# A change to a kernel

A Trainium2 kernel in Tile. Each change is traced through the code before it is run; then its result is given, and at the end why.

## The inputs

From the reference program:

~~~python
D_MODEL = 1024
BATCH = 1
SEQ = 256
DEPTH = 2
D_FF = 2816
A_GROUPS = 4
A_GROUP_DIM = 128
A_WIDTH = A_GROUPS * A_GROUP_DIM
SGU_CHUNK = 128
B_HEADS = 8
HEAD_DIM = 64
B_WIDTH = B_HEADS * HEAD_DIM
MIX_WIDTH = A_WIDTH + B_WIDTH
IN_WIDTH = 2 * A_WIDTH + 3 * B_WIDTH
DILATED_BRANCHES = ((128, 1), (512, 4), (2048, 16))
HALF_STEPS = 64
ATT_BLOCK = 64
ROPE_THETA = 10000.0
POOL_WINDOWS = (2, 4, 8, 16)
POOL_GROUP_DIM = D_MODEL // len(POOL_WINDOWS)
N_EVEN = (DEPTH + 1) // 2
N_ODD = DEPTH // 2
RMS_EPS = 1e-6
NEG_BIG = -1e30
kernel_name = 'hybrid_sgu_dilated_pool_encoder'
_drawn_inputs = setup_inputs
def setup_inputs(seed: int = 0) -> dict:
    key = jax.random.key(seed)
    ks = jax.random.split(key, 20)
    def nrm(k, shape, sc):
        return jax.random.normal(k, shape, jnp.float32) * sc
    def gain(k, shape):
        return 1.0 + 0.02 * jax.random.normal(k, shape, jnp.float32)
    return {
        'x': nrm(ks[0], (BATCH, SEQ, D_MODEL), 1.0),
        'ffn1_norm': gain(ks[1], (DEPTH, D_MODEL)),
        'ffn1_w_gate': nrm(ks[2], (DEPTH, D_MODEL, D_FF), D_MODEL ** -0.5),
        'ffn1_w_up': nrm(ks[3], (DEPTH, D_MODEL, D_FF), D_MODEL ** -0.5),
        'ffn1_w_down': nrm(ks[4], (DEPTH, D_FF, D_MODEL), D_FF ** -0.5),
        'mix_norm': gain(ks[5], (DEPTH, D_MODEL)),
        'even_w_in': nrm(ks[6], (N_EVEN, D_MODEL, IN_WIDTH), D_MODEL ** -0.5),
        'sgu_norm': gain(ks[7], (N_EVEN, A_GROUPS, A_GROUP_DIM)),
        'sgu_w_spatial': nrm(ks[8], (N_EVEN, A_GROUPS, SGU_CHUNK, SGU_CHUNK), SGU_CHUNK ** -0.5),
        'sgu_b_spatial': 1.0 + 0.1 * jax.random.normal(ks[9], (N_EVEN, A_GROUPS, SGU_CHUNK), jnp.float32),
        'attn_q_norm': gain(ks[10], (N_EVEN, HEAD_DIM)),
        'attn_k_norm': gain(ks[11], (N_EVEN, HEAD_DIM)),
        'even_w_out': nrm(ks[12], (N_EVEN, MIX_WIDTH, D_MODEL), MIX_WIDTH ** -0.5),
        'pool_w_group': nrm(ks[13], (N_ODD, len(POOL_WINDOWS), POOL_GROUP_DIM, POOL_GROUP_DIM), POOL_GROUP_DIM ** -0.5),
        'pool_scale': gain(ks[14], (N_ODD, D_MODEL)),
        'ffn2_norm': gain(ks[15], (DEPTH, D_MODEL)),
        'ffn2_w_gate': nrm(ks[16], (DEPTH, D_MODEL, D_FF), D_MODEL ** -0.5),
        'ffn2_w_up': nrm(ks[17], (DEPTH, D_MODEL, D_FF), D_MODEL ** -0.5),
        'ffn2_w_down': nrm(ks[18], (DEPTH, D_FF, D_MODEL), D_FF ** -0.5),
    }
def setup_inputs(seed=0):
    import zlib
    import numpy as np
    out = dict(_drawn_inputs(seed))
    spreads = {}
    factors = {'ffn1_norm': 4.648,
     'mix_norm': 2.925,
     'sgu_norm': 7.097,
     'attn_q_norm': 8.0,
     'attn_k_norm': 8.0,
     'pool_scale': 5.034,
     'ffn2_norm': 6.144}
    for name, (base, spread) in spreads.items():
        noise = np.random.default_rng([zlib.crc32(name.encode()), seed]).standard_normal(out[name].shape)
        drawn = base * np.exp(spread * noise) if base else spread * noise
        out[name] = __import__('jax').numpy.asarray(drawn.astype(out[name].dtype))
    for name, factor in factors.items():
        out[name] = (out[name] * factor).astype(out[name].dtype)
    return out
~~~

## The kernel

This version passes the check below.

~~~python
import math
from contextlib import ExitStack
import concourse.bass as bass
import concourse.tile as tile
from concourse import mybir
from concourse._compat import with_exitstack
F32 = mybir.dt.float32
F32R = mybir.dt.float32r
AF = mybir.ActivationFunctionType
OP = mybir.AluOpType
AX = mybir.AxisListType
P = 128
D = 1024
S = 256
FF = 2816
KD = D // P
KF = FF // P
NT = S // P
HEADS = 8
HD = 64
GROUPS = 4
EPS = 1e-6
BRANCHES = ((128, 1), (512, 4), (2048, 16))
HALF_STEPS = 64
WINDOWS = (2, 4, 8, 16)
CT = 16
STEP = 4
PC = CT // STEP
RAW = 3
NB = 4
WARM = 20
KM = 5
EXTRA_AT = 2 * 33 + 33 + 14 + 1
V_NORM = 0
V_POOL = 48
V_SGU = 56
V_N = 60
class Weights:
    def __init__(self, nc, pools, src, extra, extra_at):
        self.nc = nc
        self.raw_pool, self.w_pool = pools
        self.src = src
        self.n = src.shape[0]
        self.extra, self.extra_at = extra, extra_at
        self.raw, self.parts = {}, {}
        self.dma = self.hi = self.lo = self.pos = 0
        self.tasks, self.after = {}, {}
        self.paused = False
    def load(self, cuts=(0, CT)):
        c = self.dma
        if c >= self.n:
            return
        t = self.raw_pool.tile([P, CT * P], F32, name="raw")
        if c == self.extra_at:
            self.extra_at = None
            self.nc.sync.dma_start(t, self.extra)
            self.extra = t
            return
        for i, j in zip(cuts, cuts[1:]):
            self.nc.sync.dma_start(t[:, i * P:j * P], self.src[c, :, i * P:j * P])
        self.raw[c] = t
        self.dma += 1
    def split_hi(self, cuts=1):
        c, q = divmod(self.hi, PC)
        h = self.w_pool.tile([P, STEP * P], F32R, name="wh")
        self.parts[self.hi] = h, self.w_pool.tile([P, STEP * P], F32R, name="wl")
        raw = self.raw[c][:, q * STEP * P:(q + 1) * STEP * P]
        w = STEP * P // cuts
        for i in range(cuts):
            self.nc.scalar.activation(h[:, i * w:(i + 1) * w], raw[:, i * w:(i + 1) * w], AF.Copy)
        self.hi += 1
    def split_lo(self, cuts=1):
        c, q = divmod(self.lo, PC)
        h, l = self.parts[self.lo]
        raw = self.raw[c][:, q * STEP * P:(q + 1) * STEP * P]
        w = STEP * P // cuts
        for i in range(cuts):
            s = slice(i * w, (i + 1) * w)
            self.nc.vector.tensor_sub(l[:, s], raw[:, s], h[:, s].bitcast(F32))
        self.lo += 1
        if q == PC - 1:
            del self.raw[c]
            self.load()
    def pump(self, n):
        limit = min(self.pos // STEP + NB * PC - 1, self.n * PC)
        for _ in range(n):
            if self.hi < limit and self.hi // PC in self.raw:
                self.split_hi()
            if self.lo < min(self.hi, limit - 1) or self.lo < self.hi == self.n * PC:
                self.split_lo()
    @property
    def step(self):
        return self.pos // STEP
    def at(self, step, *tasks):
        self.tasks.setdefault(step, []).extend(tasks)
    def boundary(self):
        for f in self.tasks.pop(self.step, []):
            f()
        if not self.paused:
            self.pump(2 if self.step % 2 and self.step > 12 else 1)
        for f in self.after.pop(self.step, []):
            f()
    def take(self, n=1):
        if self.pos % STEP == 0:
            self.boundary()
        c, o = divmod(self.pos, STEP)
        assert o + n <= STEP
        while self.lo * STEP < self.pos + n:
            if self.hi == self.lo:
                self.split_hi()
            self.split_lo()
        self.pos += n
        wh, wl = self.parts.pop(c) if o + n == STEP else self.parts[c]
        return wh[:, o * P:(o + n) * P], wl[:, o * P:(o + n) * P]
@with_exitstack
def tile_encoder(ctx: ExitStack, tc: tile.TileContext, x, w, vecs, qk_gain, w_sp, b_sp, rope, mask, pool_op, eye, out):
    nc = tc.nc
    cst = ctx.enter_context(tc.tile_pool(name="cst", bufs=1))
    raw_pool = ctx.enter_context(tc.tile_pool(name="raw_pool", bufs=RAW))
    w_pool = ctx.enter_context(tc.tile_pool(name="w_pool", bufs=NB * PC))
    act = ctx.enter_context(tc.tile_pool(name="act", bufs=1))
    tmp = ctx.enter_context(tc.tile_pool(name="tmp", bufs=2))
    t2k = ctx.enter_context(tc.tile_pool(name="t2k", bufs=8))
    psum_a = ctx.enter_context(tc.tile_pool(name="psum_a", bufs=4, space=bass.MemoryType.PSUM))
    psum_b = ctx.enter_context(tc.tile_pool(name="psum_b", bufs=4, space=bass.MemoryType.PSUM))
    ctx.enter_context(tc.manual_schedule())
    W = Weights(nc, (raw_pool, w_pool), w, pool_op, EXTRA_AT)
    def bank():
        return psum_a.tile([P, 512], F32, name="bank")
    def bank2():
        return psum_b.tile([P, 512], F32, name="bank2")
    def f32(ap):
        return ap.bitcast(F32)
    vec = cst.tile([P, V_N], F32, name="vec")
    X = cst.tile([P, KD, S], F32, name="X")
    nc.sync.dma_start(vec, vecs)
    t0 = raw_pool.tile([P, CT * P], F32, name="raw")
    W.raw[0] = t0
    W.dma = 1
    for i in range(4):
        nc.sync.dma_start(X[:, 2 * i:2 * i + 2], x[:, 2 * i:2 * i + 2])
        nc.sync.dma_start(t0[:, i * 512:(i + 1) * 512], w[0, :, i * 512:(i + 1) * 512])
    W.load((0, 8, 16))
    W.load()
    ident = cst.tile([P, P], F32, name="ident")
    maskn = cst.tile([P, NT, S], F32, name="maskn")
    trig = cst.tile([P, 2, NT, HD], F32, name="trig")
    gain = cst.tile([P, 2, HD], F32, name="gain")
    wsp = cst.tile([P, GROUPS, P], F32, name="wsp")
    bsp = cst.tile([P, GROUPS, P], F32, name="bsp")
    nc.sync.dma_start(ident, eye)
    def mixer_loads():
        nc.sync.dma_start(maskn, mask)
        nc.sync.dma_start(trig, rope)
        nc.sync.dma_start(gain, bass.AP(tensor=qk_gain.tensor, offset=qk_gain.offset, ap=[[0, P], [HD, 2], [1, HD]]))
        nc.sync.dma_start(wsp, w_sp)
        nc.sync.dma_start(bsp, bass.AP(tensor=b_sp.tensor, offset=b_sp.offset, ap=[[0, P], [P, GROUPS], [1, P]]))
    W.at(40, mixer_loads)
    ones = cst.tile([P, 1], F32, name="ones")
    nc.gpsimd.memset(ones, 1.0)
    warm = cst.tile([P, S], F32R, name="warm")
    zero = cst.tile([P, S], F32, name="zero")
    nc.vector.memset(zero, 0.0)
    nc.scalar.activation(warm, zero, AF.Copy)
    ps = bank2()
    for _ in range(WARM):
        nc.tensor.matmul(ps[:, :S], lhsT=warm[:, :P], rhs=warm, start=True, stop=True)
    mhalf = cst.tile([P, 16], F32, name="mhalf")
    nc.gpsimd.memset(mhalf, -0.5)
    tab = cst.tile([P, 2, 2, NT, HD], F32, name="tab")
    def rope_tables():
        h = HD // 2
        for j, f in ((0, -1.0), (1, 8.0)):
            g = gain[:, j, :]
            for t in range(NT):
                for what, dst, src in ((0, slice(0, HD), slice(0, HD)), (1, slice(0, h), slice(h, HD)),
                                       (1, slice(h, HD), slice(0, h))):
                    nc.vector.scalar_tensor_tensor(tab[:, j, what, t, dst], trig[:, what, t, dst], f, g[:, src],
                                                   op0=OP.mult, op1=OP.mult)
    class Norm:
        def __init__(self, index):
            self.g = V_NORM + KD * index
            self.hl = act.tile([P, KD, 2, S], F32R, name="x2")
            self.h, self.l = self.hl[:, :, 0], self.hl[:, :, 1]
            self.acc = tmp.tile([P, S], F32, name="acc")
        def high(self, k):
            nc.scalar.activation(self.h[:, k], X[:, k], AF.Copy, scale=vec[:, self.g + k:self.g + k + 1])
        def low(self, k):
            nc.vector.scalar_tensor_tensor(self.l[:, k], X[:, k], vec[:, self.g + k:self.g + k + 1], f32(self.h[:, k]),
                                           op0=OP.mult, op1=OP.subtract)
        def split(self, k):
            self.high(k)
            self.low(k)
        def square(self, k, eng):
            sq = self.acc if k == 0 else tmp.tile([P, S], F32, name="sq")
            nc.scalar.activation(sq, X[:, k], AF.Square)
            if k:
                eng.tensor_tensor(self.acc, self.acc, sq, op=OP.add)
        def add(self, k, eng=nc.vector):
            self.split(k)
            self.square(k, eng)
        def columns(self):
            ps = bank2()
            for t in range(NT):
                nc.tensor.matmul(ps[:, t:t + 1], lhsT=self.acc[:, t * P:(t + 1) * P], rhs=ones, start=True, stop=True)
            v = tmp.tile([P, NT], F32, name="v")
            nc.vector.tensor_scalar(v, ps[:, :NT], 1.0 / D, EPS, op0=OP.mult, op1=OP.add)
            self.col = rsqrt(v, NT)()
        def rows(self, half=None):
            ps = bank2()
            for t in range(NT):
                nc.tensor.matmul(ps[:, t * P:(t + 1) * P], lhsT=self.col[:, t:t + 1].to_broadcast([P, P]), rhs=ident,
                                 start=True, stop=True)
            self.row = tmp.tile([P, S], F32, name="row")
            nc.scalar.activation(self.row, ps[:, :S], AF.Copy)
            if half:
                self.half = tmp.tile([P, S], F32, name="half")
                nc.scalar.activation(self.half, ps[:, :S], AF.Copy, scale=half)
    def rsqrt(v, n):
        y = tmp.tile([P, n], F32, name="rs_y")
        nc.gpsimd.tensor_tensor(y, v, mhalf[:, :n], op=OP.pow)
        def refine():
            a = tmp.tile([P, n], F32, name="rs_a")
            nc.vector.scalar_tensor_tensor(a, y, -0.5, y, op0=OP.mult, op1=OP.mult)
            nc.vector.tensor_mul(a, a, v)
            r = tmp.tile([P, n], F32, name="rs_r")
            nc.vector.scalar_tensor_tensor(r, a, 1.5, y, op0=OP.add, op1=OP.mult)
            return r
        return refine
    def mm3(ps, wh, wl, xh, xl, first, last):
        nc.tensor.matmul(ps, lhsT=wh, rhs=xh, start=first, stop=False)
        nc.tensor.matmul(ps, lhsT=wh, rhs=xl, start=False, stop=False)
        nc.tensor.matmul(ps, lhsT=wl, rhs=xh, start=False, stop=last)
    def mm2(ps, wh, wl, x2, first, last):
        nc.tensor.matmul(ps, lhsT=wh, rhs=x2.rearrange("p h s -> p (h s)"), start=first, stop=False)
        nc.tensor.matmul(ps[:, :S], lhsT=wl, rhs=x2[:, 0], start=False, stop=last)
    def half(ps):
        c = tmp.tile([P, S], F32, name="c")
        nc.scalar.activation(c, ps[:, S:], AF.Copy)
        return c
    def gather(dst, ps, c, mul):
        nc.vector.tensor_add(dst, ps[:, :S], c)
        nc.vector.tensor_mul(dst, dst, mul)
    def mm3x(ps, xh, xl, wh, wl, first, last):
        nc.tensor.matmul(ps, lhsT=xh, rhs=wh, start=first, stop=False)
        nc.tensor.matmul(ps, lhsT=xh, rhs=wl, start=False, stop=False)
        nc.tensor.matmul(ps, lhsT=xl, rhs=wh, start=False, stop=last)
    def ffn(n, nxt, store=False, first=False):
        y2 = [act.tile([P, KF // 2, 2, S], F32R, name=name) for name in ("ya", "yb")]
        def part(f, i):
            return y2[f // (KF // 2)][:, f % (KF // 2), i]
        s0 = W.step
        s1 = s0 + (8 if first else 5)
        def finish(f, pg, pu, at):
            m = {}
            def gate():
                t = m["t"] = tmp.tile([P, S], F32, name="t")
                gather(t, pg, m["c"], n.row)
                nc.scalar.activation(t, t, AF.Silu)
            def up():
                y = m["y"] = tmp.tile([P, S], F32, name="y")
                gather(y, pu, m["c"], m["t"])
                nc.scalar.activation(part(f, 0), y, AF.Copy)
            def low():
                nc.vector.tensor_sub(part(f, 1), m["y"], f32(part(f, 0)))
            W.at(at, lambda: m.update(c=half(pg)))
            W.after.setdefault(at, []).append(gate)
            W.at(at + 1, lambda: m.update(c=half(pu)))
            W.after.setdefault(at + 1, []).append(up)
            W.at(at + 2, low)
        for f in range(KF):
            pg, pu = bank(), bank2()
            order = [(b, k) for h in range(2) for b in range(2) for k in range(4 * h, 4 * h + 4)]
            blocks = []
            for q in range(PC):
                if f == 0 and q == 2:
                    break
                wh, wl = W.take(STEP)
                for i, (b, k) in enumerate(order[STEP * q:STEP * (q + 1)]):
                    c = slice(i * P, (i + 1) * P)
                    mm2((pg, pu)[b], wh[:, c], wl[:, c], n.hl[:, k], k == 0, k == KD - 1)
            if f == 0:
                last = []
                for q in range(2, PC):
                    wh, wl = W.take(STEP)
                    for i, (b, k) in enumerate(order[STEP * q:STEP * (q + 1)]):
                        c = slice(i * P, (i + 1) * P)
                        args = ((pg, pu)[b], wh[:, c], wl[:, c], n.hl[:, k], k == 0, k == KD - 1)
                        if k == KD - 1:
                            last.append(args)
                        else:
                            mm2(*args)
                for args in last:
                    mm2(*args)
                W.at(s1, n.columns)
                W.at(s1 + 2, lambda: n.rows(0.5))
            finish(f, pg, pu, max(s1 + 3 + f, s0 + 4 * f + 5))
        m = Norm(nxt) if nxt is not None else None
        for d in range(KD):
            ps = bank()
            for k in range(KF):
                wh, wl = W.take()
                mm2(ps, wh, wl, y2[k // (KF // 2)][:, k % (KF // 2)], k == 0, k == KF - 1)
            o = tmp.tile([P, S], F32, name="o")
            gather(o, ps, half(ps), n.half)
            nc.vector.tensor_add(X[:, d], X[:, d], o)
            if m:
                m.add(d)
            if store:
                nc.sync.dma_start(out[:, d], X[:, d])
        return m
    def natural(n):
        ps = [bank() for _ in range(NT)]
        for k in range(KD):
            wh, wl = W.take(4)
            for t in range(NT):
                s = slice(t * P, (t + 1) * P)
                mm3x(ps[t], n.h[:, k, s], n.l[:, k, s], wh, wl, k == 0, k == KD - 1)
        return ps
    def even_mixer(n, nxt):
        arena = act.tile([P, KF * S], F32, name="yb")
        used = [0]
        def keep(*shape):
            size = math.prod(shape)
            a = arena[:, used[0]:used[0] + size]
            used[0] += size
            return a.rearrange("p (a b) -> p a b", a=shape[0]) if len(shape) == 2 else a
        qT, kT = keep(4, S), keep(4, S)
        vv = [keep(512) for _ in range(NT)]
        gv = [keep(512) for _ in range(NT)]
        u = keep(GROUPS, S)
        cat = act.tile([P, 2, KD, S], F32R, name="ya")
        ch, cl = cat[:, 0], cat[:, 1]
        s0 = W.step
        def at(step, *tasks):
            W.at(s0 + step, *tasks)
        def gated(ps, step):
            ss = tmp.tile([P, NT, GROUPS], F32, name="ssg")
            sq, r = {}, {}
            def act_t(t):
                nc.scalar.activation(gv[t], ps[t], AF.Gelu, scale=n.col[:, t:t + 1])
                sq[t] = t2k.tile([P, GROUPS, P], F32, name="t2k")
                nc.scalar.activation(sq[t].rearrange("p g d -> p (g d)"), gv[t], AF.Square)
            def sum_t(t):
                nc.vector.tensor_reduce(ss[:, t, :], sq[t], op=OP.add, axis=AX.X)
            def root():
                v = tmp.tile([P, NT * GROUPS], F32, name="vg")
                nc.vector.tensor_scalar(v, ss.rearrange("p t g -> p (t g)"), 1.0 / P, EPS, op0=OP.mult, op1=OP.add)
                r[0] = rsqrt(v, NT * GROUPS)
            def refine():
                r[0] = r[0]().rearrange("p (t g) -> p t g", t=NT)
            def mul_t(t):
                g3 = gv[t].rearrange("p (g d) -> p g d", g=GROUPS)
                nc.vector.tensor_mul(g3, g3, r[0][:, t, :, None].to_broadcast([P, GROUPS, P]))
            at(step, lambda: act_t(0))
            at(step + 1, lambda: act_t(1), lambda: sum_t(0))
            at(step + 2, lambda: sum_t(1))
            at(step + 3, root)
            at(step + 5, refine, lambda: mul_t(0))
            at(step + 6, lambda: mul_t(1))
        def prepare(ps, j, dst, step):
            ss = tmp.tile([P, NT, HEADS], F32, name="ss")
            z, sq, m, r, pt = {}, {}, {}, {}, {}
            h = HD // 2
            def act_t(t):
                z[t] = t2k.tile([P, HEADS, HD], F32, name="t2k")
                nc.scalar.activation(z[t].rearrange("p h d -> p (h d)"), ps[t], AF.Copy, scale=n.col[:, t:t + 1])
                sq[t] = t2k.tile([P, HEADS, HD], F32, name="t2k")
                nc.scalar.activation(sq[t].rearrange("p h d -> p (h d)"), ps[t], AF.Square, scale=n.col[:, t:t + 1])
            def sum_t(t):
                nc.vector.tensor_reduce(ss[:, t, :], sq[t], op=OP.add, axis=AX.X)
                m[t] = t2k.tile([P, HEADS, HD], F32, name="t2k")
                for a, b in ((slice(0, h), slice(h, HD)), (slice(h, HD), slice(0, h))):
                    nc.gpsimd.tensor_tensor(m[t][:, :, a], z[t][:, :, b],
                                            tab[:, j, 1, t, None, a].to_broadcast([P, HEADS, h]), op=OP.mult)
            def cos_t(t):
                nc.vector.tensor_mul(z[t], z[t], tab[:, j, 0, t, None, :].to_broadcast([P, HEADS, HD]))
            def add_t(t):
                nc.vector.tensor_add(z[t], z[t], m[t])
            def root():
                v = tmp.tile([P, NT * HEADS], F32, name="ssv")
                nc.vector.tensor_scalar(v, ss.rearrange("p t h -> p (t h)"), 1.0, HD * EPS, op0=OP.mult, op1=OP.add)
                r[0] = rsqrt(v, NT * HEADS)
            def refine():
                r[0] = r[0]().rearrange("p (t h) -> p t h", t=NT)
            def mul_t(t):
                nc.vector.tensor_mul(z[t], z[t], r[0][:, t, :, None].to_broadcast([P, HEADS, HD]))
            def turn(t):
                b = bank2()
                for i in range(4):
                    nc.tensor.transpose(b[:, i * P:(i + 1) * P],
                                        z[t][:, 2 * i:2 * i + 2, :].rearrange("p h d -> p (h d)"), ident)
                nc.scalar.activation(dst[:, :, t * P:(t + 1) * P], b.rearrange("p (i s) -> p i s", i=4), AF.Copy)
            at(step, lambda: act_t(0))
            at(step + 1, lambda: act_t(1), lambda: sum_t(0))
            at(step + 2, lambda: sum_t(1))
            at(step + 3, root, lambda: cos_t(0))
            at(step + 4, lambda: add_t(0))
            at(step + 5, lambda: cos_t(1))
            at(step + 6, lambda: add_t(1))
            at(step + 7, refine, lambda: mul_t(0))
            at(step + 8, lambda: mul_t(1))
            at(step + 10, lambda: turn(0), lambda: turn(1))
        def spatial(g, step):
            a = {}
            def mix():
                ps = bank2()
                for t in range(NT):
                    nc.tensor.matmul(ps[:, t * P:(t + 1) * P], lhsT=gv[t][:, g * P:(g + 1) * P], rhs=wsp[:, g, :],
                                     start=True, stop=True)
                m = tmp.tile([P, NT, P], F32, name="t")
                nc.vector.scalar_tensor_tensor(m, ps[:, :S].rearrange("p (t s) -> p t s", t=NT),
                                               vec[:, V_SGU + g:V_SGU + g + 1],
                                               bsp[:, g, None, :].to_broadcast([P, NT, P]), op0=OP.mult, op1=OP.add)
                a[0] = tmp.tile([P, S], F32, name="y")
                nc.vector.tensor_mul(a[0], u[:, g], m.rearrange("p t s -> p (t s)"))
                nc.scalar.activation(ch[:, g], a[0], AF.Copy)
            at(step, mix)
            at(step + 1, lambda: nc.vector.tensor_sub(cl[:, g], a[0], f32(ch[:, g])))
        outs = {}
        def head(h, step):
            b = (h % 2) * HD
            tiles = {}
            def scores():
                st = tmp.tile([P, 3, NT], F32, name="st")
                p = t2k.tile([P, NT, S], F32, name="t2k")
                tiles["p"] = p, st
                ps = bank()
                for t in range(NT):
                    nc.tensor.matmul(ps[:, t * S:(t + 1) * S], lhsT=qT[b:b + HD, h // 2, t * P:(t + 1) * P],
                                     rhs=kT[b:b + HD, h // 2, :], start=True, stop=True)
                for t in range(NT):
                    nc.vector.tensor_tensor_reduce(out=p[:, t], in0=ps[:, t * S:(t + 1) * S], in1=maskn[:, t], scale=1.0,
                                                   scalar=3e38, op0=OP.add, op1=OP.min, accum_out=st[:, 0, t:t + 1])
                    nc.scalar.activation(p[:, t], p[:, t], AF.Exp, scale=-1.0, bias=st[:, 0, t:t + 1],
                                         accum_out=st[:, 1, t:t + 1])
            def scale():
                p, st = tiles["p"]
                nc.vector.reciprocal(st[:, 2], st[:, 1])
                for t in range(NT):
                    nc.vector.tensor_scalar(p[:, t], p[:, t], st[:, 2, t:t + 1], None, op0=OP.mult)
            def turn():
                p, _ = tiles.pop("p")
                pt = tiles["pt"] = t2k.tile([P, NT, S], F32, name="t2k")
                ps = bank()
                for c in range(NT):
                    for t in range(NT):
                        o = c * S + t * P
                        nc.tensor.transpose(ps[:, o:o + P], p[:, t, c * P:(c + 1) * P], ident)
                nc.scalar.activation(pt.rearrange("p c s -> p (c s)"), ps, AF.Copy)
            def output():
                if b == 0:
                    outs[0] = bank()
                ps = outs[0]
                pt = tiles.pop("pt")
                for c in range(NT):
                    nc.tensor.matmul(ps[b:b + HD, :S], lhsT=vv[c][:, h * HD:(h + 1) * HD], rhs=pt[:, c, :],
                                     start=c == 0, stop=c == NT - 1)
                if b:
                    k = GROUPS + h // 2
                    nc.scalar.activation(ch[:, k], ps[:, :S], AF.Copy)
                    nc.vector.tensor_sub(cl[:, k], ps[:, :S], f32(ch[:, k]))
            at(step, scores)
            at(step + 1, scale)
            at(step + 2, turn)
            at(step + 3, output)
        at(8, n.columns)
        at(13, n.rows)
        prepare(natural(n), 1, kT, 9)
        prepare(natural(n), 0, qT, 16)
        gated(natural(n), 24)
        for g in range(GROUPS):
            ps = bank2()
            for k in range(KD):
                wh, wl = W.take()
                mm2(ps, wh, wl, n.hl[:, k], k == 0, k == KD - 1)
            def gate(g=g, ps=ps):
                t = tmp.tile([P, S], F32, name="t")
                gather(t, ps, half(ps), n.row)
                nc.scalar.activation(u[:, g], t, AF.Gelu)
            at(26 + 2 * g, gate)
        for g in range(GROUPS):
            spatial(g, 33 + 2 * g)
        psv = []
        for t in range(NT):
            at(40, lambda t=t: nc.scalar.activation(vv[t], psv[t], AF.Copy, scale=n.col[:, t:t + 1]))
        for h in range(HEADS):
            head(h, 38 + h)
        psv += natural(n)
        m = Norm(nxt)
        W.boundary()
        ps = [bank2() for _ in range(KD // 2)]
        for k in range(KM):
            for d in range(KD):
                wh, wl = W.take()
                o = d % 2 * S
                mm3(ps[d // 2][:, o:o + S], wh, wl, ch[:, k], cl[:, k], k == 0 and o == 0, False)
        W.paused = True
        for i in range(KD // 2):
            for d in (2 * i, 2 * i + 1):
                o = d % 2 * S
                for k in range(KM, KD):
                    wh, wl = W.take()
                    mm3(ps[i][:, o:o + S], wh, wl, ch[:, k], cl[:, k], False, k == KD - 1 and o > 0)
            d = slice(2 * i, 2 * i + 2)
            nc.vector.tensor_add(X[:, d], X[:, d], ps[i].rearrange("p (d s) -> p d s", d=2))
            m.high(2 * i)
            m.high(2 * i + 1)
            W.pump(1)
            m.low(2 * i)
            m.low(2 * i + 1)
            m.square(2 * i, nc.gpsimd)
            m.square(2 * i + 1, nc.gpsimd)
        W.paused = False
        return m
    def odd_mixer(n, nxt):
        hw = act.tile([P, NT, D], F32, name="ya")
        banks = []
        for g in range(4):
            ps = bank()
            wh, wl = W.take(4)
            for t in range(NT):
                for k in range(2):
                    kk, s, c = 2 * g + k, slice(t * P, (t + 1) * P), slice(k * 256, (k + 1) * 256)
                    mm3x(ps[:, t * 256:(t + 1) * 256], n.h[:, kk, s], n.l[:, kk, s], wh[:, c], wl[:, c], k == 0, k == 1)
            if g == 1:
                n.columns()
            banks.append(ps)
        for g in range(4):
            c = slice(g * 256, (g + 1) * 256)
            nc.scalar.activation(hw[:, 0, c], banks[g][:, :256], AF.Copy, scale=n.col[:, 0:1])
            nc.vector.tensor_scalar(hw[:, 1, c], banks[g][:, 256:], n.col[:, 1:2], None, op0=OP.mult)
        m = Norm(nxt)
        op = W.extra.rearrange("p (t g s) -> p t g s", t=NT, g=4)
        first = P - max(WINDOWS) // 2
        for e in range(KD):
            ps = bank2()
            c = slice(e * P, (e + 1) * P)
            nc.tensor.matmul(ps[:, :S], lhsT=hw[:, 0, c], rhs=op[:, 0, e // 2, :], start=True, stop=False)
            nc.tensor.matmul(ps[:, first:S], lhsT=hw[:, 1, c], rhs=op[:, 1, e // 2, first:], start=False, stop=True)
            nc.vector.scalar_tensor_tensor(X[:, e], ps[:, :S], vec[:, V_POOL + e:V_POOL + e + 1], X[:, e],
                                           op0=OP.mult, op1=OP.add)
            m.high(e)
            if e:
                m.low(e - 1)
            m.square(e, nc.gpsimd)
        m.low(KD - 1)
        return m
    n = Norm(0)
    for i in range(4):
        n.split(2 * i)
        W.split_hi(2 if i == 0 else 1)
        n.split(2 * i + 1)
        W.split_lo(2 if i == 0 else 1)
        W.at(i + 1, lambda i=i: n.square(2 * i, nc.gpsimd), lambda i=i: n.square(2 * i + 1, nc.gpsimd))
    n = ffn(n, 1, first=True)
    rope_tables()
    n = even_mixer(n, 2)
    n = ffn(n, 3)
    n = ffn(n, 4)
    n = odd_mixer(n, 5)
    ffn(n, None, store=True)
_OUT = "out_dram"
def _constants():
    import numpy as np
    inv = (np.float32(10000.0) ** (-np.arange(0, HD, 2, dtype=np.float32) / np.float32(HD))).astype(np.float32)
    ang = np.arange(S, dtype=np.float32)[:, None] * inv[None, :]
    ang = np.concatenate([ang, ang], axis=-1)
    sin = np.sin(ang).astype(np.float32)
    sin[:, :HD // 2] *= -1
    rope = np.stack([np.cos(ang).astype(np.float32), sin])
    rope = rope.reshape(2, NT, P, HD).transpose(2, 0, 1, 3)
    i = np.arange(S)
    rel = i[None, :] - i[:, None]
    count = sum(((rel % dil == 0) & (abs(rel) <= HALF_STEPS * dil)).astype(np.int64) for _, dil in BRANCHES)
    mask = np.where(count > 0, -np.log(np.maximum(count, 1)), 1e30).astype(np.float32)
    mask = mask.reshape(NT, P, S).transpose(1, 0, 2)
    pool = np.zeros((4, S, S))
    for g, win in enumerate(WINDOWS):
        lo = win // 2
        start, end = np.clip(i - lo, 0, S), np.clip(i - lo + win, 0, S)
        inside = (i[:, None] >= start[None, :]) & (i[:, None] < end[None, :])
        pool[g] = inside / (end - start)[None, :] - np.eye(S)
    pool = pool.astype(np.float32).reshape(4, NT, P, S).transpose(2, 1, 0, 3).reshape(P, CT * P)
    return rope, mask, pool, np.eye(P, dtype=np.float32)
def kernel(**inputs):
    import numpy as np
    import concourse.bacc as bacc
    from concourse.bass_utils import run_bass_kernel_spmd
    a = {k: np.asarray(v) for k, v in inputs.items()}
    def stationary(m, cols=P):
        k, n = m.shape
        return m.reshape(k // P, P, n // cols, cols).transpose(2, 1, 0, 3)
    def chunks(m):
        return m.reshape(P, -1, CT * P).transpose(1, 0, 2)
    def flat(m):
        return chunks(m.transpose(1, 0, 2, 3).reshape(P, -1))
    rope, mask, pool, eye = _constants()
    def ffn(pre, layer):
        g, u = stationary(a[pre + "_w_gate"][layer]), stationary(a[pre + "_w_up"][layer])
        h = np.stack([g.reshape(KF, P, 2, 4 * P), u.reshape(KF, P, 2, 4 * P)], axis=3)
        yield h.reshape(KF, P, CT * P)
        yield flat(stationary(a[pre + "_w_down"][layer]))
    w_in, w_out = a["even_w_in"][0], a["even_w_out"][0]
    zu, zv, zq, zk, za = (w_in[:, 512 * i:512 * (i + 1)] for i in range(5))
    parts = [*ffn("ffn1", 0)]
    parts += [flat(stationary(z, 512)) for z in (zk, zq, zv)]
    parts += [flat(stationary(zu)), flat(stationary(za, 512))]
    wo = stationary(w_out)
    parts += [chunks(np.concatenate([wo[:, :, :KM].transpose(1, 2, 0, 3).reshape(P, -1),
                                     wo[:, :, KM:].transpose(1, 0, 2, 3).reshape(P, -1)], axis=1))]
    parts += [*ffn("ffn2", 0), *ffn("ffn1", 1)]
    wg = np.stack([stationary(a["pool_w_group"][0, g], 256)[0] for g in range(4)])
    parts += [flat(wg)]
    parts += [*ffn("ffn2", 1)]
    w = np.concatenate(parts)
    assert sum(len(p) for p in parts[:-2]) == EXTRA_AT
    norms = [a[k][i] for k, i in (("ffn1_norm", 0), ("mix_norm", 0), ("ffn2_norm", 0),
                                  ("ffn1_norm", 1), ("mix_norm", 1), ("ffn2_norm", 1))]
    vecs = np.concatenate([np.concatenate(norms).reshape(-1, P), a["pool_scale"][0].reshape(-1, P),
                           a["sgu_norm"][0]]).T
    arrays = {
        "x_in": a["x"][0].T.reshape(KD, P, S).transpose(1, 0, 2),
        "w_in": w,
        "vecs_in": vecs,
        "qk_gain_in": np.concatenate([a["attn_q_norm"], a["attn_k_norm"]]),
        "w_sp_in": a["sgu_w_spatial"][0].transpose(2, 0, 1),
        "b_sp_in": a["sgu_b_spatial"][0],
        "rope_in": rope,
        "mask_in": mask,
        "pool_in": pool,
        "eye_in": eye,
    }
    arrays = {k: np.ascontiguousarray(v) for k, v in arrays.items()}
    nc = bacc.Bacc("TRN2", target_bir_lowering=False, num_devices=1)
    args = [nc.dram_tensor(k, v.shape, F32, kind="ExternalInput").ap() for k, v in arrays.items()]
    args.append(nc.dram_tensor(_OUT, (P, KD, S), F32, kind="ExternalOutput").ap())
    with tile.TileContext(nc) as tc:
        tile_encoder(tc, *args)
    r = run_bass_kernel_spmd(nc, [arrays], core_ids=[0])
    o = np.asarray(r.results[0][_OUT])
    return np.ascontiguousarray(o.transpose(2, 1, 0).reshape(1, S, D))
~~~

## The check

Each version is built for the chip and then run in the instruction-level simulator with its race detector on. The run must end, and the outputs must be finite and agree with the reference within bounds. A version can fail by a data race, a semaphore race, a deadlock, NaN or inf, wrong values, a read of memory that it has not written, or a refusal by the build. The simulator fills memory that was never written with NaN and refuses most reads of bytes that still belong to an earlier tile. Tile gives a tile its slot at its first write; tiles of one tag take their slots in the order in which the code first writes them, while other ready work may be reordered; a deadlock over slots is found when the kernel is built.

## Change 1, to the kernel above

~~~diff
--- before.py
+++ after.py
@@ -44,7 +44,7 @@
         self.extra, self.extra_at = extra, extra_at
         self.raw, self.parts = {}, {}
         self.dma = self.hi = self.lo = self.pos = 0
-        self.tasks, self.after = {}, {}
+        self.tasks, self.later = {}, {}
         self.paused = False
     def load(self, cuts=(0, CT)):
         c = self.dma
@@ -93,12 +93,14 @@
         return self.pos // STEP
     def at(self, step, *tasks):
         self.tasks.setdefault(step, []).extend(tasks)
+    def after(self, step, *tasks):
+        self.later.setdefault(step, []).extend(tasks)
     def boundary(self):
         for f in self.tasks.pop(self.step, []):
             f()
         if not self.paused:
             self.pump(2 if self.step % 2 and self.step > 12 else 1)
-        for f in self.after.pop(self.step, []):
+        for f in self.later.pop(self.step, []):
             f()
     def take(self, n=1):
         if self.pos % STEP == 0:
@@ -231,16 +233,23 @@
         nc.tensor.matmul(ps, lhsT=wh, rhs=xh, start=first, stop=False)
         nc.tensor.matmul(ps, lhsT=wh, rhs=xl, start=False, stop=False)
         nc.tensor.matmul(ps, lhsT=wl, rhs=xh, start=False, stop=last)
-    def mm2(ps, wh, wl, x2, first, last):
+    def mm2(ps, wh, wl, x2, first, last, wide=True):
+        if not wide:
+            return mm3(ps[:, :S], wh, wl, x2[:, 0], x2[:, 1], first, last)
         nc.tensor.matmul(ps, lhsT=wh, rhs=x2.rearrange("p h s -> p (h s)"), start=first, stop=False)
         nc.tensor.matmul(ps[:, :S], lhsT=wl, rhs=x2[:, 0], start=False, stop=last)
-    def half(ps):
+    def other(ps, wide=True):
+        if not wide:
+            return None
         c = tmp.tile([P, S], F32, name="c")
         nc.scalar.activation(c, ps[:, S:], AF.Copy)
         return c
     def gather(dst, ps, c, mul):
-        nc.vector.tensor_add(dst, ps[:, :S], c)
-        nc.vector.tensor_mul(dst, dst, mul)
+        if c is None:
+            nc.vector.tensor_mul(dst, ps[:, :S], mul)
+        else:
+            nc.vector.tensor_add(dst, ps[:, :S], c)
+            nc.vector.tensor_mul(dst, dst, mul)
     def mm3x(ps, xh, xl, wh, wl, first, last):
         nc.tensor.matmul(ps, lhsT=xh, rhs=wh, start=first, stop=False)
         nc.tensor.matmul(ps, lhsT=xh, rhs=wl, start=False, stop=False)
@@ -263,46 +272,40 @@
                 nc.scalar.activation(part(f, 0), y, AF.Copy)
             def low():
                 nc.vector.tensor_sub(part(f, 1), m["y"], f32(part(f, 0)))
-            W.at(at, lambda: m.update(c=half(pg)))
-            W.after.setdefault(at, []).append(gate)
-            W.at(at + 1, lambda: m.update(c=half(pu)))
-            W.after.setdefault(at + 1, []).append(up)
+            W.at(at, lambda: m.update(c=other(pg, wide)))
+            W.after(at, gate)
+            W.at(at + 1, lambda: m.update(c=other(pu, wide)))
+            W.after(at + 1, up)
             W.at(at + 2, low)
+        wide = not first
         for f in range(KF):
             pg, pu = bank(), bank2()
-            order = [(b, k) for h in range(2) for b in range(2) for k in range(4 * h, 4 * h + 4)]
-            blocks = []
+            late = []
             for q in range(PC):
-                if f == 0 and q == 2:
-                    break
                 wh, wl = W.take(STEP)
-                for i, (b, k) in enumerate(order[STEP * q:STEP * (q + 1)]):
+                for i in range(STEP):
+                    k = q // 2 * STEP + i
                     c = slice(i * P, (i + 1) * P)
-                    mm2((pg, pu)[b], wh[:, c], wl[:, c], n.hl[:, k], k == 0, k == KD - 1)
+                    args = ((pg, pu)[q % 2], wh[:, c], wl[:, c], n.hl[:, k], k == 0, k == KD - 1, wide)
+                    if f == 0 and k == KD - 1:
+                        late.append(args)
+                    else:
+                        mm2(*args)
+            for args in late:
+                mm2(*args)
             if f == 0:
-                last = []
-                for q in range(2, PC):
-                    wh, wl = W.take(STEP)
-                    for i, (b, k) in enumerate(order[STEP * q:STEP * (q + 1)]):
-                        c = slice(i * P, (i + 1) * P)
-                        args = ((pg, pu)[b], wh[:, c], wl[:, c], n.hl[:, k], k == 0, k == KD - 1)
-                        if k == KD - 1:
-                            last.append(args)
-                        else:
-                            mm2(*args)
-                for args in last:
-                    mm2(*args)
                 W.at(s1, n.columns)
                 W.at(s1 + 2, lambda: n.rows(0.5))
             finish(f, pg, pu, max(s1 + 3 + f, s0 + 4 * f + 5))
         m = Norm(nxt) if nxt is not None else None
         for d in range(KD):
+            wide = not (store and d == KD - 1)
             ps = bank()
             for k in range(KF):
                 wh, wl = W.take()
-                mm2(ps, wh, wl, y2[k // (KF // 2)][:, k % (KF // 2)], k == 0, k == KF - 1)
+                mm2(ps, wh, wl, y2[k // (KF // 2)][:, k % (KF // 2)], k == 0, k == KF - 1, wide)
             o = tmp.tile([P, S], F32, name="o")
-            gather(o, ps, half(ps), n.half)
+            gather(o, ps, other(ps, wide), n.half)
             nc.vector.tensor_add(X[:, d], X[:, d], o)
             if m:
                 m.add(d)
@@ -476,7 +479,7 @@
                 mm2(ps, wh, wl, n.hl[:, k], k == 0, k == KD - 1)
             def gate(g=g, ps=ps):
                 t = tmp.tile([P, S], F32, name="t")
-                gather(t, ps, half(ps), n.row)
+                gather(t, ps, other(ps), n.row)
                 nc.scalar.activation(u[:, g], t, AF.Gelu)
             at(26 + 2 * g, gate)
         for g in range(GROUPS):
~~~

### Trace

1. The diff, in its order.
 - `self.after` (a dict) becomes `self.later`, and a method `after` appends to it. `boundary` pops `self.later`. This is host bookkeeping only.
 - `mm2` gains `wide=True`. When it is false, it calls `mm3` on `ps[:, :S]` with `x2[:, 0]` and `x2[:, 1]`. PSUM columns 256 to 511 are then untouched.
 - `half(ps)` becomes `other(ps, wide=True)`, which returns None when not wide. Otherwise it copies `ps[:, S:]` into a `tmp` tile of tag `c`.
 - `gather` accepts `c is None` and then does one multiply from PSUM.
 - In `ffn`, `finish` now calls `other(pg, wide)` and `other(pu, wide)` inside lambdas. `wide = not first` is set before the f loop. The block order is rewritten with `q` and `late`.
 - In the down loop, `wide = not (store and d == KD - 1)` is set per `d` and passed to `mm2` and `other`.
 - In `even_mixer`, `half(ps)` becomes `other(ps)`.

2. Does the method `after` collide with an instance attribute? The constructor now sets `self.tasks, self.later = {}, {}`, so no attribute hides the method. Both users are `W.after(at, gate)` and `W.after(at + 1, up)`. The order inside `boundary` stays tasks, pump, later, so `m["c"]` is set before `gate` reads it.

3. Is the matmul order the same as before? The old list over h, b, k gave q=0: pg k 0-3; q=1: pu k 0-3; q=2: pg k 4-7; q=3: pu k 4-7. The new code has `k = q // 2 * STEP + i` and bank `q % 2`. At q=0 this gives pg k 0-3, at q=1 pu k 0-3, at q=2 pg k 4-7, and at q=3 pu k 4-7. The two agree, and so does the weight slice `c`. For f=0 the deferred calls are q=2,i=3 and q=3,i=3, both with k=7, issued after the loop as pg then pu. Their `wh` and `wl` slices come from steps 2 and 3. No later `take` runs before they are issued, so no split is queued between them.

4. Is the narrow accumulation sound? With wide false, k=0 runs `start=True` on `ps[:, :256]`, then adds wh·xl and wl·xh. k=1..6 add, and k=7 ends with `stop=True`. The Trainium skill's PSUM page says the first matmul clears the bits of the whole bank in the written quadrants and overwrites only what it names. Each of pg and pu has its own bank, so no other group's bits are lost. The sum in columns 0-255 is the full wh·xh + wh·xl + wl·xh, so None for the other half is mathematically right. Columns 256-511 of that tile receive no write at all.

5. Is the None form of `gather` legal? `nc.vector.tensor_mul(dst, ps[:, :S], mul)` has one PSUM input and one SBUF input, with fp32 output in SBUF. The PSUM page allows VectorE at most one tensor input from PSUM, which this keeps. All operands start at partition 0.

6. Which value of `wide` does the lambda see? `finish` is a nested function, and `wide` is neither its parameter nor a lambda default. It is the local variable of `ffn`, read when the task runs. The question is whether every task runs while `wide` still has the value its matmuls used.

7. The first ffn has first=True, so `wide` is False in the f loop. Here s0=0 and s1=8.
 - f=0: at = max(11, 5) = 11. Step 11 is the last step of f=2, where `wide` is False. `other` returns None, and `gather` reads `ps[:, :256]`. Correct.
 - f=10: at = max(21, 45) = 45. f=11 covers steps 44-47, so `wide` is False. Correct.
 - f=20: at = max(31, 85) = 85, with the pu task at 86 and `low` at 87. f=21 covers steps 84-87, still False.
 - f=21: at = max(32, 89) = 89, with pu at 90 and `low` at 91. The f loop ends with pos = 352, which is step 88. Steps 89 and 90 therefore fall in the down loop.

8. The down loop then starts. At d=0, `wide = not (store and d == KD - 1)` with store=False gives True. `take()` at pos 352 runs boundary 88. After k=0..3, pos is 356, and the take for k=4 runs boundary 89. It calls `m.update(c=other(pg, wide))` with `wide` True. So `nc.scalar.activation(c, ps[:, S:], AF.Copy)` reads columns 256-511 of the bank of f=21.

9. Who wrote those columns? For this tile the writers are the f=21 matmuls through `mm3(ps[:, :S], ...)`, on columns 0-255 only. Could older contents be there? Tag `bank` has four slots in `psum_a`, and its only users so far are pg of f=0..21, all narrow. Hence no earlier tile wrote columns 256-511 either, and the bytes were never written. The warm-up uses `bank2` from another pool. At step 90 the same happens with pu. In `psum_b` the users are `ps[:, :S]` of the warm-up, `columns` (2 columns), `rows` (256 columns) and the narrow pu tiles, so its upper halves are also unwritten.

10. Could anything write the region before the read? The down bank of d=0 is a different tile, first written at k=0 with a 512-wide matmul. It takes the next slot, while the f=21 tile is still to be read, so it does not cover that tile's columns. The read of unwritten PSUM is certain on every schedule. Had it been let through, NaN would flow by `gather` into `t`, then `y` and X.

11. The other ffn calls. ffn 2 to 4 have first=False, so `wide` is True in the f loop. In the down loop it stays True until d=7 of the storing call. The f=21 tasks run at steps 4f+5 to 4f+7 relative to s0, early in d=0, with matching values. At d=7 the narrow matmuls and `other(ps, wide)` are evaluated at once with the same False. That use is consistent. `other(ps)` in `even_mixer` matches its default-wide matmuls.

12. Weighing: block order, narrow accumulation and the narrow last output block all hold. One fault stands: the late-bound `wide` is flipped to True at the start of the first ffn's down loop, before the f=21 tasks at steps 89 and 90. Since nothing ever wrote those upper halves, the forecast is a refused read of never-written PSUM, met before any NaN could reach the output check.

Verdict before the run: it reads memory that it has not written, or goes out of bounds (chance of passing: 2 in 100).

### Result

The version read memory that it had not written, or went out of bounds.

~~~text
RuntimeError: Attempt to read data for psum tensor bank_1832 (id: 46) accessed memory that's uninitialized
~~~

## Trying a fix

Steps 8 and 9 of the trace found this fault. The tensor `bank_1832` in the message carries the tag of `pg`, which fits the read that `other(pg, wide)` makes at step 89 for f=21. The repair must give each call of `finish` the width of its own matmuls; a default on `finish` also covers `pu`.

~~~diff
--- before.py
+++ after.py
@@ -261,5 +261,5 @@
         s0 = W.step
         s1 = s0 + (8 if first else 5)
-        def finish(f, pg, pu, at):
+        def finish(f, pg, pu, at, wide=not first):
             m = {}
             def gate():
~~~

The default is evaluated when `finish` is defined, so its lambdas no longer see the assignment in the down loop. The f=21 tasks at steps 89 and 90 then get None from `other` and read only columns 0-255. In the other ffn calls the value is True, as for their matmuls. No tile, slot count or space total grows. The late block at f=0 and the narrow last output block keep matching widths, so a second hidden fault is unlikely. Chance of passing: 95 in 100.

The patched version passed the check.

The run confirms that the default on `finish` clears the refused read and that the whole program passes in the simulator; the patched version was not run on a chip. It cures the fault: each task now has the width of its own matmuls. It gives up nothing of the change and adds no order. Defaults on the two lambdas that call `other` would bind the same value.

## Why change 1 failed

The rule is that of step 6: a lambda reads a local of the enclosing function when it runs, so a flag must still have the value that the matmuls of its tile used. Before the change nothing hung on this: every `mm2` wrote all 512 columns, and `half(ps)` had no flag.

On a chip the result would depend on stale data: `gather` would add whatever those columns held to the product, and only a content of zero would leave it right. The Trainium skill's PSUM page says data persists from the previous kernel, and that only the first kernel in a fresh process reads 0.0. Not run.

The trace in hindsight. The forecast was right, and by the true cause. Steps 6 to 8 decided it: late binding, task step 89 against loop end 88, and the flip to True.

Step 9 is false in "its only users so far are pg of f=0..21": by boundary 89 the d=0 tile of the down loop had also been written, 512 wide, with k=0..3. Step 10 sets this right: it is the tile after f=21's, so it lies in another slot and covers none of the columns read.

The message settles that the `bank` read is met first, before that of `pu`. The patched version passed, which supports steps 3 to 5 on block order and the narrow path in the simulator.

To carry over. When a change gives a deferred lambda a flag from the enclosing function, compare the step at which the last task runs with each later assignment to that name.
